# A change to a kernel

A Trainium2 kernel in raw Bass for eight cores. Each change is traced through the code before it is run; then its result is given, and at the end why.

## The inputs

From the reference program:

~~~python
D_MODEL = 1024
BATCH = 1
SEQ = 1024
DEPTH = 1
D_MIX = D_MODEL
CONV_WIDTH = D_MIX // 2
CONV_K = 3
ATTN_HEADS = 8
HEAD_DIM = 64
ATTN_WIDTH = ATTN_HEADS * HEAD_DIM
IDX_HEADS = 8
IDX_DIM = 64
TOPK_MAX = 256
Q_BLOCK = 128
GROUP_DIM = 64
N_GROUPS = D_MIX // GROUP_DIM
NORM_EPS = 1e-6
NEG_INF = -1e30
IN_SPLIT_SIZES = (CONV_WIDTH, CONV_WIDTH, CONV_WIDTH, CONV_WIDTH,
                  ATTN_WIDTH, ATTN_WIDTH, ATTN_WIDTH, ATTN_WIDTH,
                  IDX_HEADS * IDX_DIM, IDX_DIM, IDX_HEADS)
IN_COLS = sum(IN_SPLIT_SIZES)
kernel_name = "hybrid_shortconv_dsa_alibi_adaln"
_drawn_inputs = setup_inputs
def setup_inputs(seed: int = 0) -> dict:
    key = jax.random.key(seed)
    ks = jax.random.split(key, 12)
    f32 = jnp.float32
    x = jax.random.normal(ks[0], (BATCH, SEQ, D_MODEL), f32)
    c = jax.random.normal(ks[1], (BATCH, D_MODEL), f32)
    w_ada = jax.random.normal(ks[2], (DEPTH, D_MODEL, 3 * D_MODEL), f32) * (0.5 * D_MODEL ** -0.5)
    b_ada = jax.random.normal(ks[3], (DEPTH, 3 * D_MODEL), f32) * 0.02
    w_in = jax.random.normal(ks[4], (DEPTH, D_MODEL, IN_COLS), f32) * (D_MODEL ** -0.5)
    conv_w = jax.random.normal(ks[5], (DEPTH, CONV_K, CONV_WIDTH), f32) * (CONV_K ** -0.5)
    conv_b = jax.random.normal(ks[6], (DEPTH, CONV_WIDTH), f32) * 0.02
    idx_k_gain = 1.0 + 0.02 * jax.random.normal(ks[7], (DEPTH, IDX_DIM), f32)
    idx_k_bias = 0.02 * jax.random.normal(ks[8], (DEPTH, IDX_DIM), f32)
    mix_norm_gain = 1.0 + 0.02 * jax.random.normal(ks[9], (DEPTH, D_MIX), f32)
    w_out = jax.random.normal(ks[10], (DEPTH, D_MIX, D_MODEL), f32) * (D_MIX ** -0.5)
    final_gain = 1.0 + 0.02 * jax.random.normal(ks[11], (D_MODEL,), f32)
    return {"x": x, "c": c, "w_ada": w_ada, "b_ada": b_ada, "w_in": w_in,
            "conv_w": conv_w, "conv_b": conv_b, "idx_k_gain": idx_k_gain,
            "idx_k_bias": idx_k_bias, "mix_norm_gain": mix_norm_gain,
            "w_out": w_out, "final_gain": final_gain}
def setup_inputs(seed=0):
    import zlib
    import numpy as np
    out = dict(_drawn_inputs(seed))
    spreads = {}
    factors = {'conv_b': 8.0,
     'idx_k_gain': 4.777,
     'idx_k_bias': 5.523,
     'mix_norm_gain': 8.0,
     'final_gain': 2.824}
    for name, (base, spread) in spreads.items():
        noise = np.random.default_rng([zlib.crc32(name.encode()), seed]).standard_normal(out[name].shape)
        drawn = base * np.exp(spread * noise) if base else spread * noise
        out[name] = __import__('jax').numpy.asarray(drawn.astype(out[name].dtype))
    for name, factor in factors.items():
        out[name] = (out[name] * factor).astype(out[name].dtype)
    return out
~~~

## The kernel

This version passes the check below. Parts that the changes do not touch are left out, as marked.

~~~python
from contextlib import ExitStack
import concourse.bass as bass
from concourse import mybir
CORES = 8
P = 128
S = 1024
DM = 1024
KT = DM // P
NT = S // P
HALF = 512
HD = 64
HEADS = 8
PAIRS = HEADS // 2
GROUPS = HALF // HD
CT = HALF // P
# ... lines 16 to 24 left out
CW = P + HALO
COL = {"cb": 0, "cc": 512, "cx": 1024, "cz": 1536, "q": 2048, "k": 2560, "v": 3072, "az": 3584, "qi": 4096}
COL_KI = 4608
KIW = HD + HEADS
V_C, V_SCALE, V_SHIFT, V_CW, V_CB, V_GAIN, V_KG, V_KB, V_OWN, V_END = 0, 8, 16, 24, 36, 40, 48, 49, 50, 52
# ... lines 30 to 34 left out
ACT = mybir.ActivationFunctionType
# ... lines 36 to 47 stand in the diff
    with ExitStack() as ctx:
        def sb(name, shape, dt, stack=ctx):
# ... lines 50 to 52 left out
        def sem(name):
            return ctx.enter_context(nc.semaphore(name))
        def region(*spec):
# ... lines 56 to 63 stand in the diff
        k_raw, k_sq, z_k, ki_s, qi2, qi_raw, _, over_first = region(
            ("k_raw", [P, S], F32), ("k_sq", [P, NT, HD], F32), ("z_k", [P, NT, HD], F32), ("ki_s", [P, S], F32R),
# ... lines 66 to 75 left out
        _, wki_cat, wki_raw, wi_cat, centre, centre_gain = region(
            ("before_wki", [P, 6 * S], F32), ("wki_cat", [P, KT, P], F32R), ("wki_raw", [P, KT, KIW], F32),
            ("wi_cat", [P, KT, 2 * HEADS], F32R), ("centre", [P, 2, HD], F32), ("centre_gain", [P, P], F32))
        _, k2_raw, k2_hi = region(("before_k2", [P, 4 * S], F32), ("k2_raw", [P, SLAB], F32), ("k2_hi", [P, SLAB], F32R))
        _, k2_lo = region(("before_k2_lo", [P, 4 * S], F32), ("k2_lo", [P, SLAB], F32R))
        k_s = sb("k_s", [P, HEADS, S], F32R)
        (ring_raw,) = region(("ring_raw", [P, SLOTS, SLAB], F32))
        ring_lo = sb("ring_lo", [P, SLOTS, SLAB], F32R)
        ring_hi = sb("ring_hi", [P, SLOTS, SLAB], F32R)
        (h_raw,) = region(("h_raw", [P, KT, 2, CW], F32))
        h_own = sb("h_own", [P, KT, 2, CW], F32R)
# ... lines 87 to 90 left out
        (silu_row,) = region(("silu_row", [P, S], F32))
        z_gate = sb("z_gate", [P, 2, HALF], F32)
        ident = sb("ident", [P, P], F32)
        ones = sb("ones", [P, 1], F32)
        vec = sb("vec", [P, V_END], F32)
# ... lines 96 to 99 left out
        silu_c = sb("silu_c", [P, 3, KT], F32)
        half_gain = sb("half_gain", [P, KT], F32)
# ... lines 102 to 119 left out
        def row(t, r, width=HALF):
# ... lines 121 to 127 left out
        y_sq, y_c, o_raw, tap_out = row(late_a, 0), row(late_a, 4), row(late_a, 5), late_a[:, 3, HALF:HALF + P]
        b_v2, b_v = row(late_a, 3), late_a[:, 5, HALF:S]
        conv_in = late_b[:, 0:2, 0:4 * CW].rearrange("p t (a c n) -> p t a c n", a=2, c=2)
        final_gain, x_own, gate_part, gate_all = (rows2(late_b, r) for r in (0, 2, 4, 6))
        result, scaled, fin_sq = rows2(late_a, 0), rows2(late_a, 2), rows2(late_a, 4)
        ps_l = ps("ps_l", [P, 2, S])
        ps_p = ps("ps_p", [P, 2, HALF])
        ps_m = ps("ps_m", [P, 2, HALF])
        vec_in = sem("vec_in")
        x_loaded = [sem(f"x_loaded{i}") for i in range(KT)]
        ki_in = sem("ki_in")
# ... lines 139 to 142 left out
        late_in = sem("late_in")
        stored = [sem("stored0"), sem("stored1")]
        const_step = sem("const_step")
# ... lines 146 to 150 left out
        silu_spread = sem("silu_spread")
# ... lines 152 to 157 left out
        mod_made = sem("mod_made")
# ... lines 159 to 163 left out
        w_low = sem("w_low")
        w_used = sem("w_used")
# ... lines 166 to 169 left out
        centre_scaled = sem("centre_scaled")
        centre_turned = sem("centre_turned")
        centre_done = sem("centre_done")
# ... lines 173 to 176 left out
        ki_z = sem("ki_z")
        ki_turned = sem("ki_turned")
# ... lines 179 to 183 left out
        k_low = sem("k_low")
        qi_copied = sem("qi_copied")
# ... lines 186 to 200 left out
        gate_added = sem("gate_added")
# ... lines 202 to 209 left out
        u_made = sem("u_made")
# ... lines 211 to 216 left out
        selected = sem("selected")
# ... lines 218 to 225 left out
        var_done = sem("var_done")
# ... lines 227 to 234 stand in the diff
        fin_base = sem("fin_base")
# ... lines 236 to 238 left out
        silu_saved = sem("silu_saved")
        own_scaled = sem("own_scaled")
# ... lines 241 to 247 stand in the diff
        own_low = sem("own_low")
# ... lines 249 to 260 left out
        def loaded(name):
            if name in APART:
                return apart_in[APART.index(name)], 16
            i = PLACE[name]
            return w_loaded[i % SLOTS], 16 * (i // SLOTS + 1)
        def part(ring, name, **shape):
            form = "p (k n) -> p k n" if shape else None
            if name == "k2":
# ... lines 269 to 278 stand in the diff
        def in_halves(t):
            return t.rearrange("p (h n) -> p h n", h=2)
# ... lines 281 to 290 left out
        def cols(half):
            return slice(half * HALF, (half + 1) * HALF)
        def bank_of_v(t):
            return ps_m[:, t, :] if t < 2 else ps_l[:, (t - 2) % 4 // 2, cols(t % 2)]
        def doubled(t):
            return t.rearrange("p (g c n) -> p g c n", c=2, n=HD)
# ... lines 297 to 300 left out
        def groups(t):
            return t.rearrange("p (g n) -> p g n", n=HD)
# ... lines 303 to 306 left out
        def _(sp):
            sp.dma_start(vec[:], vecs).then_inc(vec_in, 16)
            def load_x(kt):
                sp.dma_start(x_in[:, kt, :], xt[:, kt, :]).then_inc(x_loaded[kt], 16)
            def load(name):
                i = PLACE[name]
                if i >= SLOTS:
                    before = STREAM[i - SLOTS]
                    if before in SPLIT:
                        sp.wait_ge(w_used, USED[before] + 1)
                    else:
                        sp.wait_ge(gate_added, int(before[1:]) + 1)
                sp.dma_start(ring_raw[:, i % SLOTS, :], stream[i]).then_inc(w_loaded[i % SLOTS], 16)
            def load_ada(a, kt):
# ... lines 321 to 341 stand in the diff
                sp.dma_start(wv_raw[:, 2 * i:2 * i + 2, :], w_v[:, 2 * i:2 * i + 2, :]).then_inc(v_in[i], 16)
            for name in STREAM[PLACE["k3"] + 1:]:
# ... lines 344 to 360 stand in the diff
            for h in range(2):
                sp.wait_ge(stored[h], 16)
        @block.gpsimd
        def _(pool):
            G = nc.gpsimd
# ... lines 366 to 383 left out
            def slab_low(name):
                pool.wait_ge(w_high, SPLIT[name] + 1)
                G.tensor_tensor(part(ring_lo, name), part(ring_raw, name), part(ring_hi, name).bitcast(F32),
                                ALU.subtract).then_inc(w_low, 1)
# ... lines 388 to 402 left out
            G.affine_select(out=score[:, OWN:S], in_=score[:, OWN:S], compare_op=ALU.is_ge, fill=NEG, base=0,
                            pattern=[[-1, P]], channel_multiplier=1).then_inc(const_done, 1)
# ... lines 405 to 410 stand in the diff
                two = slice(2 * i, 2 * i + 2)
                G.tensor_tensor(wv_lo[:, two, :], wv_raw[:, two, :], wv_hi[:, two, :].bitcast(F32),
                                ALU.subtract).then_inc(wv_low, 1)
# ... lines 414 to 418 left out
            G.memset(gate_part, 0.0).then_inc(gate_cleared, 1)
            G.iota(neg_dist, pattern=[[HALF, 2], [1, HALF]], base=-OWN, channel_multiplier=-1,
                   allow_small_or_imprecise_dtypes=True).then_inc(dist_made, 1)
# ... lines 422 to 428 stand in the diff
                G.tensor_tensor(gate_part, gate_part, part(ring_raw, f"g{k}", k=2, n=HALF), ALU.add).then_inc(gate_added, 1)
# ... lines 430 to 461 left out
            slab_low("cx3")
            conv_taps(1)
# ... lines 464 to 471 stand in the diff
            act.wait_ge(vec_in, 16)
            A.activation(silu_c[:, 0, :], vec[:, V_C:V_C + KT], ACT.Tanh, scale=0.5).then_inc(silu_tanh, 1)
            def square(kt):
                act.wait_ge(x_loaded[kt], 16)
                if kt >= 4:
                    act.wait_ge(x_summed, kt - 3)
                A.activation(sq[:, sq_slot(kt), :], x_in[:, kt, :], ACT.Square).then_inc(x_sq, 1)
            def scaled_high(kt):
                act.wait_ge(mod_made, kt + 1)
                A.activation(h_hi[:, kt, :], x_in[:, kt, :], ACT.Copy, scale=mod[:, 0, kt:kt + 1]).then_inc(h_high, 1)
            def slab_high(name):
                act.wait_ge(*loaded(name))
# ... lines 484 to 506 stand in the diff
            A.activation(root[:, 0, :], ps_m[:, 0, 0:NT], ACT.Sqrt, scale=1.0 / DM, bias=eps[:, 0:1]).then_inc(r_root, 1)
            act.wait_ge(r_spread, 1)
            A.activation(in_halves(r_all[:]), ps_m[:], ACT.Copy).then_inc(r_copied, 1)
# ... lines 510 to 513 left out
            def own_shifted(kt):
                if kt == 0:
                    act.wait_ge(own_scaled, 1)
                act.wait_ge(mod_made, KT + kt + 1)
                A.activation(h_raw[:, kt, 0, :], h_raw[:, kt, 0, :], ACT.Identity, scale=mod[:, 0, kt:kt + 1],
                             bias=mod[:, 1, kt:kt + 1]).then_inc(own_made, 1)
            def turned_high(dst, src, turned, done):
                for half in range(2):
                    act.wait_ge(turned, half + 1)
                    A.activation(dst[:, 2 * half:2 * half + 2, :, 0, :], two_pairs(src, half), ACT.Copy).then_inc(done, 1)
            def values_weight_high(i):
                act.wait_ge(v_in[i], 16)
# ... lines 526 to 549 stand in the diff
            act.wait_ge(ki_var, 1)
            A.activation(root_k[:, 0, :], kvar[:], ACT.Sqrt, scale=1.0 / HD, bias=eps[:, 0:1]).then_inc(ki_root, 1)
            keys_high(0)
            slab_high("k3")
            values_weight_high(0)
            values_weight_high(1)
            act.wait_ge(ki_turned, 1)
            for half in range(2):
                A.activation(ki_s[0:HD, cols(half)], ps_l[0:HD, 0, cols(half)], ACT.Identity,
                             bias=vec[0:HD, V_KB:V_KB + 1]).then_inc(ki_high, 1)
            act.wait_ge(w_used, USED["qi3"] + 1)
            A.activation(doubled(qi_raw[:]), groups(ps_p[:, 0, :]).unsqueeze(2).to_broadcast([P, HEADS, 2, HD]),
                         ACT.Copy).then_inc(qi_copied, 1)
            values_weight_high(2)
            turned_high(qi2, ps_p, qi_turned, qi_high)
            for i in range(HEADS):
                act.wait_ge(scored, i + 1)
                A.activation(bank_of_score(i), bank_of_score(i), ACT.Relu).then_inc(relu_done, 1)
# ... lines 568 to 576 left out
            def value_high(t):
                act.wait_ge(v_mm, t + 1)
                if t == 0:
                    act.wait_ge(rel_added, HEADS)
                A.activation(v_s[:, t, :, 0:HD], groups(bank_of_v(t)), ACT.Copy, scale=root[:, 1, t:t + 1]).then_inc(v_high, 1)
# ... lines 582 to 584 left out
            def gate_slab(k):
                act.wait_ge(*loaded(f"g{k}"))
                A.activation(part(ring_raw, f"g{k}"), part(ring_raw, f"g{k}"), ACT.Copy,
                             scale=silu_c[:, 2, k:k + 1]).then_inc(gate_scaled, 1)
# ... lines 589 to 605 left out
            slab_high("q2")
            act.wait_ge(w_used, USED["cb3"] + 1)
# ... lines 608 to 617 stand in the diff
            act.wait_ge(bv_summed, 1)
            A.activation(b_v2[0:2, :], ps_p[0:2, 0, :], ACT.Copy).then_inc(bv_taken, 1)
# ... lines 620 to 640 left out
            def turned_p_high(h):
                for half in range(2):
                    act.wait_ge(p_turned, 2 * h + half + 1)
# ... lines 644 to 654 stand in the diff
                    last = A.activation(rs[:, 0, 1, h:h + 1], var[:, 1, h:h + 1], ACT.Sqrt, scale=1.0 / HD,
                                        bias=tiny[:, h:h + 1])
                last.then_inc(rs_root, 1)
            def conv_started(t):
                act.wait_ge(u_made, t + 1)
                A.activation(conv_t[:, t * P:(t + 1) * P], u[:, t * CW + 2:t * CW + 2 + P], ACT.Identity,
                             scale=vec[:, V_CW + 2 * CT + t:V_CW + 2 * CT + t + 1],
                             bias=vec[:, V_CB + t:V_CB + t + 1]).then_inc(conv_first, 1)
            for h in range(HEADS):
# ... lines 664 to 666 left out
                if h == 0:
                    slab_high("cc3")
                    slab_high("cx3")
                if h < 2:
# ... lines 671 to 698 stand in the diff
# ... lines 699 to 702 left out
        def _(dve):
# ... lines 704 to 715 left out
            def modulate(a, kt, silu):
                dve.wait_ge(ada_in[kt], 16 * (a + 1))
                V.tensor_tensor_reduce(ada[:, kt, :], ada[:, kt, :], silu, 1.0,
                                       vec[:, (V_SCALE, V_SHIFT)[a] + kt:(V_SCALE, V_SHIFT)[a] + kt + 1],
                                       ALU.mult, ALU.add, mod[:, a, kt:kt + 1]).then_inc(mod_made, 1)
            def sum_square(kt):
                dve.wait_ge(x_sq, kt + 1)
                if kt > 1:
                    dve.wait_ge(x_summed, kt - 1)
                V.tensor_tensor(sq[:, 0, :], sq[:, 0, :], sq[:, sq_slot(kt), :], ALU.add).then_inc(x_summed, 1)
            def scaled_low(kt):
                dve.wait_ge(h_high, kt + 1)
# ... lines 728 to 748 stand in the diff
# ... lines 749 to 753 left out
            def turned_low(dst, src, high, done):
                for half in range(2):
                    dve.wait_ge(high, half + 1)
                    two = slice(2 * half, 2 * half + 2)
                    V.tensor_tensor(dst[:, two, :, 1, :], two_pairs(src, half), dst[:, two, :, 0, :].bitcast(F32),
# ... lines 759 to 788 stand in the diff
# ... lines 789 to 822 left out
            def queries_scaled():
                dve.wait_ge(w_used, USED["q3"] + 1)
                for half in range(2):
                    four = slice(4 * half, 4 * half + 4)
                    V.tensor_tensor(doubled(q_raw[:, half, :]),
# ... lines 828 to 838 stand in the diff
                link(V.tensor_scalar(junk[:], score[:], cand[:, 0:1].bitcast(F32), 0.0, ALU.is_ge, ALU.add,
# ... lines 840 to 908 left out
            def normalise(pr):
# ... lines 910 to 912 left out
                for h in (2 * pr, 2 * pr + 1):
# ... lines 914 to 939 stand in the diff
                    dve.wait_ge(gate_spread, 1)
                    V.tensor_scalar(gate_all, ps_p[:], 1.0, None, ALU.mult).then_inc(gate_copied, 1)
# ... lines 942 to 946 left out
# ... lines 947 to 958 stand in the diff
                dve.wait_ge(out_mm, h + 1)
                link(V.tensor_tensor(result[:, h, :], ps_p[:, h, :], gate_all[:, h, :], ALU.mult))
# ... lines 961 to 972 left out
        def _(pe):
            T = nc.tensor
            pe.wait_ge(const_step, 2)
            pe.wait_ge(silu_done, 1)
            for t in range(KT):
# ... lines 978 to 989 stand in the diff
# ... lines 990 to 996 left out
            def first_keys(c, kt):
                if kt == 0:
                    pe.wait_ge(w_low, SPLIT[f"k{c}"] + 1)
                    if c == 1:
                        pe.wait_ge(centre_done, 1)
                for half in range(2):
# ... lines 1003 to 1027 stand in the diff
                    last.then_inc(x_mm, 1)
            def keys_half(c, half, first=0, last=KT):
                for kt in range(first, last):
                    ins = keys(c, kt, half)
                if half == 1 and last == KT:
                    ins.then_inc(w_used, 1)
            def project_slab(group, i, dst):
                name = f"{group}{i}"
                pe.wait_ge(w_low, SPLIT[name] + 1)
                hi, lo = (part(r, name, k=2, n=HALF) for r in (ring_hi, ring_lo))
                for j in range(2):
                    kt = 2 * i + j
                    T.matmul(dst, own_tok(kt, 1), hi[:, j, :], start=(kt == 0), stop=False)
                    T.matmul(dst, own_tok(kt, 1), lo[:, j, :], start=False, stop=False)
                    last = T.matmul(dst, own_tok(kt, 0), hi[:, j, :], start=False, stop=(kt == KT - 1))
                last.then_inc(w_used, 1)
# ... lines 1044 to 1046 left out
            def turn(dst, src, n=4):
                for t in range(n):
                    last = T.transpose(dst[:, t * P:(t + 1) * P], src[:, t * P:(t + 1) * P], ident[:])
                return last
            def turn_heads(bank, src, half, done):
# ... lines 1052 to 1082 stand in the diff
                dst = ps_p[:, 1, 0:2 * HEADS]
# ... lines 1084 to 1095 stand in the diff
                    pe.wait_ge(k_low, 6)
# ... lines 1097 to 1186 left out
            def weigh(h):
# ... lines 1188 to 1194 left out
                for kt in range(NT):
                    if kt % 4 == 0:
                        pe.wait_ge(pt_low, 2 * h + kt // 4 + 1)
                    for half in range(2):
                        last = T.matmul(dst, pt[:, h % 2, half, kt * P:(kt + 1) * P], v_s[:, kt, h, :],
# ... lines 1200 to 1217 stand in the diff
                    logits(h + 2)
# ... lines 1219 to 1230 left out
                if h == 4:
                    pe.wait_ge(gate_copied, 1)
                    pe.wait_ge(conv_tap, 2 * CT)
                    turn(ps_p[:, 1, :], conv_t).then_inc(conv_turned, 1)
                if h == 7:
                    pe.wait_ge(y_made, 1)
                    turn(ps_p[:, 0, :], y_c).then_inc(y_turned, 1)
            weigh(HEADS - 1)
            pe.wait_ge(y_made, 1 + 4)
            turn(ps_l[:, 1, 0:HALF], y_a, 2).then_inc(y_turned, 1)
            project_out(0)
            project_out(1)
            pe.wait_ge(y_made, 1 + 6)
# ... lines 1244 to 1252 stand in the diff
                project_out(KT - 1, [half])
# ... lines 1254 to 1261 left out
    x2, w, wa, wo = np.asarray(x)[0], tiles(np.asarray(w_in)[0]), tiles(np.asarray(w_ada)[0]), np.asarray(w_out)[0]
# ... lines 1263 to 1281 left out
    both = np.stack([wa_t[DM:2 * DM].reshape(KT, P, DM), wa_t[0:DM].reshape(KT, P, DM)])
# ... lines 1283 to 1293 left out
    for core in range(CORES):
# ... lines 1295 to 1299 left out
    ins = {n: nc.dram_tensor(n, a.shape, F32, kind="ExternalInput").ap() for n, a in maps[0].items()}
# ... lines 1301 to 1305 left out
~~~

## The check

Each version is built for the chip and then run in the instruction-level simulator with its race detector on. The run must end, and the outputs must be finite and agree with the reference within bounds. A version can fail by a data race, a semaphore race, a deadlock, NaN or inf, wrong values, a read of memory that it has not written, or a refusal by the build. The simulator fills memory that was never written with NaN and refuses most reads of bytes that still belong to an earlier tile.

## Change 1, to the kernel above

~~~diff
--- before.py
+++ after.py
@@ -36,12 +36,11 @@
 SLAB = 1024
 SLOTS = 5
 STREAM = (["k0", "k1"] + [f"qi{i}" for i in range(4)] + ["k3"]
-          + [f"{n}{i}" for n in ("az", "cz", "cb", "q", "g") for i in range(4)]
-          + [n for t in range(CT) for n in (f"cc{t}", f"cx{t}")]
-          + [f"g{i}" for i in range(4, KT)] + [f"wo{i}" for i in (0, 1, 2, 3, 4, 7)])
-APART = ["wo5", "wo6"]
+          + [f"{n}{i}" for n in ("az", "cz", "cb", "q") for i in range(4)] + [f"g{i}" for i in range(KT)]
+          + [n for t in range(CT) for n in (f"cc{t}", f"cx{t}")] + [f"wo{i}" for i in range(3)])
+APART = [f"wo{i}" for i in range(3, KT)]
 PLACE = {n: i for i, n in enumerate(STREAM + APART)}
-SPLIT = {n: i for i, n in enumerate([n for n in STREAM if n[0] not in "gw"] + [f"wo{i}" for i in range(KT)])}
+SPLIT = {n: i for i, n in enumerate(n for n in STREAM if n[0] not in "gw")}
 USED = {n: i for i, n in enumerate(["k0", "k1"] + [f"qi{i}" for i in range(4)] + ["k2"] + list(SPLIT)[6:])}
 TAKEN = {1: 0, 0: 1, 2: 2, 3: 3}
 def build(nc, xt, xo, vecs, w_ki, w_ada, w_v, w_k2, stream, gate_bias, fgain_in, out):
@@ -56,8 +55,7 @@
             with ExitStack() as st:
                 return [sb(name, shape, dt, st) for name, shape, dt in spec]
         late_b, late_a = region(("late_b", [P, KT, S], F32), ("late_a", [P, KT, S], F32))
-        _, yt_hi, yt_lo = region(("before_yt", [P, (2 * KT - 2) * S], F32), ("yt_hi", [P, KT, P], F32R),
-                                 ("yt_lo", [P, KT, P], F32R))
+        _, yt = region(("before_yt", [P, (2 * KT - 2) * S], F32), ("yt", [P, KT, P], F32))
         h_both = sb("h_both", [P, 2, KT, S], F32R)
         h_lo, h_hi = h_both[:, 0], h_both[:, 1]
         (x_in,) = region(("x_in", [P, KT, S], F32))
@@ -227,8 +225,7 @@
         rs_root = sem("rs_root")
         y_made = sem("y_made")
         y_turned = sem("y_turned")
-        y_high = sem("y_high")
-        y_low = sem("y_low")
+        y_ready = sem("y_ready")
         out_mm = sem("out_mm")
         out_added = sem("out_added")
         fin_squared = sem("fin_squared")
@@ -241,7 +238,7 @@
         k2_high = sem("k2_high")
         silu_moved = sem("silu_moved")
         k2_low = sem("k2_low")
-        apart_in = [sem("apart_in0"), sem("apart_in1")]
+        apart_in = [sem(f"apart_in{i}") for i in range(len(APART))]
         u_clear = sem("u_clear")
         own_made = sem("own_made")
         own_high = sem("own_high")
@@ -269,10 +266,9 @@
                 slab = (k2_raw if ring is ring_raw else k2_hi if ring is ring_hi else k2_lo)[:]
             elif name in APART:
                 at = APART.index(name)
-                if ring is ring_hi:
-                    return (h_lo[:, 4:6, HALF:S], h_hi[:, 0:2, HALF:S])[at]
-                r = (2, 6)[at]
-                return (late_b if ring is ring_raw else h_lo)[:, r:r + 2, HALF:S]
+                if at == 4:
+                    return late_a[:, KT - 1, :].rearrange("p (k n) -> p k n", k=2)
+                return (late_b[:, 2:4, HALF:S], late_b[:, 4:6, HALF:S], late_b[:, 6:8, HALF:S], late_a[:, 0:2, HALF:S])[at]
             else:
                 slab = ring[:, PLACE[name] % SLOTS, :]
             return slab.rearrange(form, **shape) if form else slab
@@ -321,21 +317,37 @@
                 if a == 1:
                     sp.wait_ge(mod_made, kt + 1)
                 sp.dma_start(ada[:, kt, :], w_ada[a, kt]).then_inc(ada_in[kt], 16)
+            sp.dma_start(wki_raw[:].rearrange("p k n -> p (k n)"), w_ki).then_inc(ki_in, 16)
+            load_ada(0, 0)
             load_x(0)
-            load_ada(0, 0)
-            sp.dma_start(wki_raw[:].rearrange("p k n -> p (k n)"), w_ki).then_inc(ki_in, 16)
             load("k0")
+            load_ada(0, 1)
             load_x(1)
-            load_ada(0, 1)
             load("k1")
-            for kt in range(2, KT):
-                load_x(kt)
-                load_ada(0, kt)
+            load_ada(0, 2)
+            load_x(2)
+            load_ada(0, 3)
+            load_x(3)
+            load_ada(0, 4)
+            load_ada(0, 5)
+            load_x(4)
+            load_ada(0, 6)
+            load_x(5)
+            load_ada(0, 7)
+            load_x(6)
+            load_x(7)
             sp.dma_start(k2_raw[:], w_k2).then_inc(k2_in, 16)
-            for kt in range(KT):
+            for kt in range(3):
                 load_ada(1, kt)
-            for i in range(4):
-                load(f"qi{i}")
+            load("qi0")
+            load_ada(1, 3)
+            load("qi1")
+            load_ada(1, 4)
+            load_ada(1, 5)
+            load("qi2")
+            load_ada(1, 6)
+            load_ada(1, 7)
+            load("qi3")
             load("k3")
             for i in range(4):
                 sp.wait_ge(mod_made, KT + i + 1)
@@ -344,17 +356,17 @@
                 if name == "g0":
                     sp.wait_ge(gate_cleared, 1)
                     sp.dma_start(gate_part[0:1], gate_bias.rearrange("(a h n) -> a h n", a=1, h=2)).then_inc(bias_in, 16)
-                if name == "cx2":
+                if name == "wo0":
                     sp.wait_ge(v_mm, NT)
+                    sp.wait_ge(selected, 1)
                     for at, apart in enumerate(APART):
                         sp.dma_start(part(ring_raw, apart), stream[PLACE[apart]].rearrange("p (k n) -> p k n", k=2)
                                      ).then_inc(apart_in[at], 16)
-                if name == "wo7":
-                    sp.wait_ge(u_made, CT)
-                    sp.dma_start(x_own, xo.rearrange("p (h n) -> p h n", h=2)).then_inc(late_in, 16)
-                    sp.dma_start(final_gain, fgain_in.rearrange("(a h n) -> a h n", a=1, h=2).to_broadcast([P, 2, HALF])
-                                 ).then_inc(late_in, 16)
                 load(name)
+            sp.wait_ge(u_made, CT)
+            sp.dma_start(x_own, xo.rearrange("p (h n) -> p h n", h=2)).then_inc(late_in, 16)
+            sp.dma_start(final_gain, fgain_in.rearrange("(a h n) -> a h n", a=1, h=2).to_broadcast([P, 2, HALF])
+                         ).then_inc(late_in, 16)
             for h in range(2):
                 sp.wait_ge(out_done, h + 1)
                 sp.dma_start(out[:, h * HALF:(h + 1) * HALF], scaled[:, h, :]).then_inc(stored[h], 16)
@@ -405,6 +417,8 @@
             pool.wait_ge(mod_made, KT + 4)
             for i in range(4):
                 slab_low(f"qi{i}")
+            pool.wait_ge(k2_high, 1)
+            G.tensor_tensor(k2_lo[:], k2_raw[:], k2_hi[:].bitcast(F32), ALU.subtract).then_inc(k2_low, 1)
             slab_low("k3")
             for i in range(4):
                 pool.wait_ge(wv_high, i + 1)
@@ -422,7 +436,7 @@
             for i in range(4):
                 slab_low(f"q{i}")
             pool.wait_ge(bias_in, 16)
-            for k in range(KT // 2):
+            for k in range(KT):
                 pool.wait_ge(gate_scaled, k + 1)
                 if k > 0:
                     pool.wait_ge(gate_added, k)
@@ -464,8 +478,6 @@
             for t in range(2, CT):
                 conv_product(t)
                 conv_taps(t)
-            for i in range(KT):
-                slab_low(f"wo{i}")
         @block.scalar
         def _(act):
             A = nc.scalar
@@ -484,23 +496,25 @@
                 A.activation(part(ring_hi, name), part(ring_raw, name), ACT.Copy).then_inc(w_high, 1)
             act.wait_ge(const_step, 1)
             A.activation(tiny[:, 0:1], eps[:], ACT.Sqrt)
-            square(0)
-            act.wait_ge(silu_spread, 1)
-            A.activation(in_halves(silu_row[:]), ps_m[:], ACT.Copy).then_inc(silu_saved, 1)
-            scaled_high(0)
             act.wait_ge(ki_in, 16)
             A.activation(wki_cat[:, :, 0:HD], wki_raw[:, :, 0:HD], ACT.Copy).then_inc(ki_w_high, 1)
             A.activation(wi_cat[:, :, 0:HEADS], wki_raw[:, :, HD:KIW], ACT.Copy).then_inc(ki_w_high, 1)
+            act.wait_ge(silu_spread, 1)
+            A.activation(in_halves(silu_row[:]), ps_m[:], ACT.Copy).then_inc(silu_saved, 1)
+            act.wait_ge(x_loaded[0], 16)
+            scaled_high(0)
             slab_high("k0")
+            square(0)
             square(1)
             scaled_high(1)
             slab_high("k1")
-            for kt in range(2, KT):
+            for kt in range(2, KT - 2):
                 square(kt)
-                if kt < 6:
-                    scaled_high(kt)
-            scaled_high(6)
-            scaled_high(7)
+                scaled_high(kt)
+            square(KT - 2)
+            square(KT - 1)
+            scaled_high(KT - 2)
+            scaled_high(KT - 1)
             act.wait_ge(k2_in, 16)
             A.activation(k2_hi[:], k2_raw[:], ACT.Copy).then_inc(k2_high, 1)
             act.wait_ge(x_mm, 1)
@@ -526,24 +540,27 @@
                 act.wait_ge(mod_made, KT + 4 + i + 1)
                 two = slice(2 * i, 2 * i + 2)
                 A.activation(wv_hi[:, two, :], wv_raw[:, two, :], ACT.Copy).then_inc(wv_high, 1)
-            for kt in range(3):
+            def own_halves_high(a):
+                act.wait_ge(own_made, 4 * a + 4)
+                four = slice(4 * a, 4 * a + 4)
+                A.activation(h_own[:, four, 1, :], h_raw[:, four, 0, :], ACT.Copy).then_inc(own_high, 1)
+            for kt in range(4):
                 own_shifted(kt)
             act.wait_ge(k_raw_made, 1)
             A.activation(ps_l[:, 0, :], silu_row[:], ACT.Copy).then_inc(silu_moved, 1)
-            own_shifted(3)
             slab_high("qi0")
+            own_halves_high(0)
             keys_high(1)
             slab_high("qi1")
             own_shifted(4)
             own_shifted(5)
+            slab_high("qi2")
             own_shifted(6)
             own_shifted(7)
-            act.wait_ge(own_made, KT)
-            A.activation(h_own[:, :, 1, :], h_raw[:, :, 0, :], ACT.Copy).then_inc(own_high, 1)
+            own_halves_high(1)
             A.activation(shift2[:, :, 0], mod[:, 1, :], ACT.Copy).then_inc(shift_high, 1)
             act.wait_ge(ki_bias, 1)
             A.activation(k_raw[0:HD, :], k_raw[0:HD, :], ACT.Identity, bias=b_ki[0:HD, 0:1]).then_inc(ki_copied, 1)
-            slab_high("qi2")
             act.wait_ge(ki_tok, 1)
             A.activation(k_sq[:], ki_parts(0), ACT.Square).then_inc(ki_sq, 1)
             slab_high("qi3")
@@ -608,10 +625,12 @@
             A.activation(c_b[:], ps_p[:, 0, :], ACT.Copy).then_inc(cb_copied, 1)
             slab_high("q3")
             value_high(4)
-            for k in range(KT // 2):
+            for k in range(KT - 3):
+                gate_slab(k)
+            value_high(5)
+            for k in range(KT - 3, KT):
                 gate_slab(k)
             slab_high("cc0")
-            value_high(5)
             slab_high("cx0")
             slab_high("cc1")
             value_high(6)
@@ -644,11 +663,11 @@
                     if h >= 2:
                         act.wait_ge(pv_done, h - 1)
                     A.activation(pt[:, h % 2, 0, cols(half)], ps_l[:, 1, cols(half)], ACT.Copy).then_inc(pt_high, 1)
-            def mixed_high(n, first, last, bank):
+            def mixed(n, first, last, bank):
                 act.wait_ge(y_turned, n + 1)
                 for kt in range(first, last):
-                    A.activation(yt_hi[:, kt, :], bank[:, (kt - first) * P:(kt - first + 1) * P], ACT.Copy,
-                                 scale=half_gain[:, kt:kt + 1]).then_inc(y_high, 1)
+                    A.activation(yt[:, kt, :], bank[:, (kt - first) * P:(kt - first + 1) * P], ACT.Copy,
+                                 scale=half_gain[:, kt:kt + 1]).then_inc(y_ready, 1)
             def attention_root(pr):
                 act.wait_ge(var_done, 2 * (pr + 1) + (1 if pr >= 2 else 0))
                 for h in (2 * pr, 2 * pr + 1):
@@ -671,28 +690,17 @@
                     conv_copy(h + 2)
                 if h < CT:
                     conv_started(h)
-                if h == 3:
-                    slab_high("wo0")
-                    slab_high("wo1")
-                if h == 4:
-                    slab_high("wo2")
-                    slab_high("wo3")
-                if h == 5:
-                    slab_high("wo4")
-                    slab_high("wo5")
                 if h == 6:
                     act.wait_ge(var_done, 1 + 4)
                     A.activation(rs[:, 0, 0, :], var[:, 0, :], ACT.Sqrt, scale=1.0 / HD, bias=eps[:, 0:1]).then_inc(rs_root, 1)
                     attention_root(0)
                     attention_root(1)
-                    slab_high("wo6")
             attention_root(2)
-            mixed_high(0, 0, CT, ps_p[:, 0, :])
-            mixed_high(1, CT, CT + 2, ps_l[:, 1, 0:HALF])
-            slab_high("wo7")
+            mixed(0, 0, CT, ps_p[:, 0, :])
+            mixed(1, CT, CT + 2, ps_l[:, 1, 0:HALF])
             attention_root(3)
-            mixed_high(2, CT + 2, CT + 3, ps_l[:, 1, HALF:])
-            mixed_high(3, CT + 3, KT, ps_m[:, 0, :])
+            mixed(2, CT + 2, CT + 3, ps_l[:, 1, HALF:])
+            mixed(3, CT + 3, KT, ps_m[:, 0, :])
             for h in range(2):
                 act.wait_ge(out_added, h + 1)
                 A.activation(fin_sq[:, h, :], result[:, h, :], ACT.Square, accum_out=fin[:, h:h + 1]).then_inc(fin_squared, 1)
@@ -728,21 +736,29 @@
                 V.scalar_tensor_tensor(h_lo[:, kt, :], x_in[:, kt, :], mod[:, 0, kt:kt + 1], h_hi[:, kt, :].bitcast(F32),
                                        ALU.mult, ALU.subtract).then_inc(h_low, 1)
             silu_bank = ps_m[:].rearrange("p a n -> p (a n)")
-            dve.wait_ge(silu_saved, 1)
+            dve.wait_ge(const_step, 7)
+            V.tensor_scalar(centre_gain[:], centre_gain[:], vec[:, V_KG:V_KG + 1], None, ALU.mult).then_inc(centre_scaled, 1)
+            dve.wait_ge(silu_spread, 1)
             modulate(0, 0, silu_bank)
             scaled_low(0)
-            dve.wait_ge(const_step, 7)
-            V.tensor_scalar(centre_gain[:], centre_gain[:], vec[:, V_KG:V_KG + 1], None, ALU.mult).then_inc(centre_scaled, 1)
-            for kt in range(1, KT):
-                modulate(0, kt, silu_bank if kt < 6 else silu_row[:])
-                if kt < KT - 1:
-                    sum_square(kt)
+            dve.wait_ge(centre_turned, 1)
+            V.tensor_scalar(centre[:, 1, :], ps_p[:, 1, 0:HD], 1.0, None, ALU.mult).then_inc(centre_done, 1)
+            for kt in range(1, 4):
+                modulate(0, kt, silu_bank)
                 scaled_low(kt)
-                if kt == 3:
-                    dve.wait_ge(centre_turned, 1)
-                    V.tensor_scalar(centre[:, 1, :], ps_p[:, 1, 0:HD], 1.0, None, ALU.mult).then_inc(centre_done, 1)
-                if kt == KT - 2:
-                    sum_square(KT - 1)
+                sum_square(kt)
+            modulate(0, 4, silu_bank)
+            modulate(0, 5, silu_bank)
+            scaled_low(4)
+            sum_square(4)
+            modulate(0, 6, silu_bank)
+            scaled_low(5)
+            sum_square(5)
+            modulate(0, 7, silu_bank)
+            sum_square(6)
+            scaled_low(6)
+            sum_square(7)
+            scaled_low(7)
             def keys_scaled(c):
                 dve.wait_ge(w_used, USED[f"k{c}"] + 1)
                 V.tensor_tensor(bank_of_k(c), bank_of_k(c), in_halves(r_all[:]), ALU.mult).then_inc(k_scaled, 1)
@@ -759,30 +775,34 @@
                                     ALU.subtract).then_inc(done, 1)
             def shift(kt, silu=silu_row[:]):
                 modulate(1, kt, silu)
+            def own_halves_low(a):
+                dve.wait_ge(own_high, a + 1)
+                four = slice(4 * a, 4 * a + 4)
+                V.tensor_tensor(h_own[:, four, 0, :], h_raw[:, four, 0, :], h_own[:, four, 1, :].bitcast(F32),
+                                ALU.subtract).then_inc(own_low, 1)
             shift(0)
-            shift(1)
             dve.wait_ge(r_root, 1)
             V.reciprocal(root[:, 1, :], root[:, 0, :]).then_inc(r_inverse, 1)
-            dve.wait_ge(k2_high, 1)
-            V.tensor_tensor(k2_lo[:], k2_raw[:], k2_hi[:].bitcast(F32), ALU.subtract).then_inc(k2_low, 1)
+            shift(1)
             shift(2)
+            shift(3)
             dve.wait_ge(r_copied, 1)
             V.tensor_tensor(h_raw[:, :, 0, :], x_in[:, :, OWN - HALO:S],
                             r_all[:, OWN - HALO:S].unsqueeze(1).to_broadcast([P, KT, CW]), ALU.mult).then_inc(own_scaled, 1)
             dve.wait_ge(ki_mm, 1)
             dve.wait_ge(own_scaled, 1)
             V.tensor_tensor(k_raw[:], ps_l[:, 0, :], r_all[:], ALU.mult).then_inc(k_raw_made, 1)
-            shift(3)
             keys_scaled(1)
             dve.wait_ge(silu_moved, 1)
-            for kt in range(4, KT):
-                shift(kt, ps_l[:, 0, :])
+            shift(4, ps_l[:, 0, :])
+            shift(5, ps_l[:, 0, :])
             keys_low(1)
+            own_halves_low(0)
+            shift(6, ps_l[:, 0, :])
+            shift(7, ps_l[:, 0, :])
             dve.wait_ge(ki_bias_mm, 1)
             V.tensor_scalar(b_ki[0:HD, :], ps_l[0:HD, 0, 0:1], 1.0, None, ALU.mult).then_inc(ki_bias, 1)
-            dve.wait_ge(own_high, 1)
-            V.tensor_tensor(h_own[:, :, 0, :], h_raw[:, :, 0, :], h_own[:, :, 1, :].bitcast(F32),
-                            ALU.subtract).then_inc(own_low, 1)
+            own_halves_low(1)
             keys_scaled(0)
             dve.wait_ge(ki_sq, 1)
             V.tensor_reduce(kvar[:], k_sq[:], axis=mybir.AxisListType.X, op=ALU.add).then_inc(ki_var, 1)
@@ -828,11 +848,6 @@
                                     groups(ps_p[:, 1, :])[:, four, :].unsqueeze(2).to_broadcast([P, 4, 2, HD]),
                                     head_scale[:, four].unsqueeze(2).unsqueeze(3).to_broadcast([P, 4, 2, HD]),
                                     ALU.mult).then_inc(q_scaled, 1)
-            def gate_sum(k):
-                dve.wait_ge(*loaded(f"g{k}"))
-                dve.wait_ge(gate_added, k)
-                V.scalar_tensor_tensor(gate_part, part(ring_raw, f"g{k}", k=2, n=HALF), silu_c[:, 2, k:k + 1], gate_part,
-                                       ALU.mult, ALU.add).then_inc(gate_added, 1)
             link(V.memset(cand[:], 0))
             def bisect(i):
                 junk = over_first if i <= 2 else over
@@ -914,26 +929,14 @@
                     at = slice(h * HD, (h + 1) * HD)
                     V.scalar_tensor_tensor(y_a[:, at], o_raw[:, at], rs[:, 1, 1, h:h + 1], z_gate[:, 0, at], ALU.mult,
                                            ALU.mult).then_inc(y_made, 1)
-            def mixed_low(first, last, bank):
-                dve.wait_ge(y_high, last)
-                for kt in range(first, last):
-                    V.scalar_tensor_tensor(yt_lo[:, kt, :], bank[:, (kt - first) * P:(kt - first + 1) * P],
-                                           half_gain[:, kt:kt + 1], yt_hi[:, kt, :].bitcast(F32), ALU.mult,
-                                           ALU.subtract).then_inc(y_low, 1)
             value_low(7)
             turned_low(q2, ps_m, q_high, q_low)
             mask(0)
             mask(1)
-            gate_sum(4)
             for h in range(HEADS):
                 turned_p_low(h)
                 if h + 2 < HEADS:
                     mask(h + 2)
-                if h == 0:
-                    gate_sum(5)
-                if h == 1:
-                    gate_sum(6)
-                    gate_sum(7)
                 if h in (2, 4):
                     sum_out(h // 2 - 1)
                 if h == 3:
@@ -947,12 +950,8 @@
             normalise(0)
             normalise(1)
             normalise(2)
-            mixed_low(0, CT, ps_p[:, 0, :])
             sum_out(3)
-            mixed_low(CT, CT + 2, ps_l[:, 1, 0:HALF])
-            mixed_low(CT + 2, CT + 3, ps_l[:, 1, HALF:])
             normalise(3)
-            mixed_low(CT + 3, KT, ps_m[:, 0, :])
             dve.wait_ge(late_in, 32)
             dve.wait_ge(gate_copied, 1)
             for h in range(2):
@@ -978,12 +977,15 @@
                 last = T.matmul(ps_m[:, t // 4, t % 4 * P:(t % 4 + 1) * P], silu_c[:, 2, t:t + 1].to_broadcast([P, P]),
                                 ident[:], start=True, stop=True)
             last.then_inc(silu_spread, 1)
-            def keys(c, kt, half):
+            def keys(c, kt, half, parts=(0, 1)):
                 hi, lo = (part(r, f"k{c}", k=KT, n=P)[:, kt, :] for r in (ring_hi, ring_lo))
                 dst = bank_of_k(c)[:, half, :]
-                T.matmul(dst, hi, h_hi[:, kt, cols(half)], start=(kt == 0), stop=False)
-                T.matmul(dst, hi, h_lo[:, kt, cols(half)], start=False, stop=False)
-                return T.matmul(dst, lo, h_hi[:, kt, cols(half)], start=False, stop=(kt == KT - 1))
+                if 0 in parts:
+                    T.matmul(dst, hi, h_hi[:, kt, cols(half)], start=(kt == 0), stop=False)
+                    ins = T.matmul(dst, hi, h_lo[:, kt, cols(half)], start=False, stop=False)
+                if 1 in parts:
+                    ins = T.matmul(dst, lo, h_hi[:, kt, cols(half)], start=False, stop=(kt == KT - 1))
+                return ins
             def index_key(kt):
                 if kt == 0:
                     pe.wait_ge(ki_w_low, 1)
@@ -1003,25 +1005,21 @@
                     last = keys(c, kt, half)
                 if kt == KT - 1:
                     last.then_inc(w_used, 1)
+            pe.wait_ge(centre_scaled, 1)
+            T.transpose(ps_p[:, 1, 0:HD], centre_gain[0:HD, :], ident[0:HD, 0:HD]).then_inc(centre_turned, 1)
             for kt in range(KT):
                 index_key(kt)
                 first_keys(0, kt)
-                if kt == 0:
-                    pe.wait_ge(centre_scaled, 1)
-                    T.transpose(ps_p[:, 1, 0:HD], centre_gain[0:HD, :], ident[0:HD, 0:HD]).then_inc(centre_turned, 1)
                 if kt == KT - 1:
                     pe.wait_ge(r_inverse, 1)
                     for t in range(NT):
                         last = T.matmul(ps_m[:, t // 4, t % 4 * P:(t % 4 + 1) * P],
                                         root[:, 1, t:t + 1].to_broadcast([P, P]), ident[:], start=True, stop=True)
                     last.then_inc(r_spread, 1)
-                if kt == 1:
-                    first_keys(1, 0)
-                if kt >= 1:
-                    first_keys(1, kt)
-                if kt == 6:
+                first_keys(1, kt)
+                if kt == KT - 2:
                     pe.wait_ge(x_summed, KT - 1)
-                    pe.wait_ge(mod_made, 6)
+                    pe.wait_ge(mod_made, KT)
                     pe.wait_ge(silu_saved, 1)
                     for t in range(NT):
                         last = T.matmul(ps_m[:, 0, t:t + 1], sq[:, 0, t * P:(t + 1) * P], ones[:, 0:1], start=True, stop=True)
@@ -1052,31 +1050,32 @@
                 for h in range(4):
                     last = T.transpose(bank[:, half, h * P:(h + 1) * P], src[:, half, h * P:(h + 1) * P], ident[:])
                 last.then_inc(done, 1)
+            def keys_parts(c, half, which, first=0, last=KT):
+                for kt in range(first, last):
+                    ins = keys(c, kt, half, (which,))
+                return ins
             pe.wait_ge(r_copied, 1)
-            pe.wait_ge(k2_low, 1)
-            keys_half(2, 0)
-            keys_half(2, 1, 0, 2)
+            pe.wait_ge(k2_high, 1)
+            keys_parts(2, 0, 0)
+            keys_parts(2, 1, 0, 0, 4)
+            pe.wait_ge(own_low, 1)
+            pe.wait_ge(k_low, 2)
+            project_slab("qi", 0, ps_p[:, 0, :])
+            project_slab("qi", 1, ps_p[:, 0, :])
             pe.wait_ge(mod_made, 2 * KT)
             pe.wait_ge(k_raw_made, 1)
             for kt in range(KT):
                 last = T.matmul(ps_l[0:HD, 0, 0:1], wki_raw[:, kt, 0:HD], mod[:, 1, kt:kt + 1], start=(kt == 0),
                                 stop=(kt == KT - 1))
             last.then_inc(ki_bias_mm, 1)
-            keys_half(2, 1, 2, 4)
+            keys_parts(2, 1, 0, 4, 6)
+            pe.wait_ge(own_low, 2)
+            project_slab("qi", 2, ps_p[:, 0, :])
             pe.wait_ge(ki_copied, 1)
             for t in range(NT):
                 last = T.matmul(ps_l[:, 0, t * P:(t + 1) * P], k_raw[:, t * P:(t + 1) * P],
                                 centre[:].rearrange("p a n -> p (a n)"), start=True, stop=True)
             last.then_inc(ki_tok, 1)
-            pe.wait_ge(own_low, 1)
-            pe.wait_ge(k_low, 2)
-            project_slab("qi", 0, ps_p[:, 0, :])
-            project_slab("qi", 1, ps_p[:, 0, :])
-            project_slab("qi", 2, ps_p[:, 0, :])
-            pe.wait_ge(ki_z, 1)
-            for t in range(NT):
-                last = T.transpose(ps_l[0:HD, 0, t * P:(t + 1) * P], z_k[:, t, :], ident[:])
-            last.then_inc(ki_turned, 1)
             project_slab("qi", 3, ps_p[:, 0, :])
             pe.wait_ge(ki_w_low, 2)
             for kt in range(KT):
@@ -1084,12 +1083,19 @@
                 T.matmul(dst, own_tok(kt, 1), wi_cat[:, kt, :], start=(kt == 0), stop=False)
                 last = T.matmul(dst[:, 0:HEADS], own_tok(kt, 0), wi_cat[:, kt, 0:HEADS], start=False, stop=(kt == KT - 1))
             last.then_inc(wi_mm, 1)
-            keys_half(2, 1, 4, 5)
+            keys_parts(2, 1, 0, 6, 8)
+            pe.wait_ge(k2_low, 1)
+            keys_parts(2, 0, 1, 0, 4)
             pe.wait_ge(qi_copied, 1)
             turn_heads(ps_p, in_halves(qi_raw[:]), 0, qi_turned)
             pe.wait_ge(wi_taken, 1)
             turn_heads(ps_p, in_halves(qi_raw[:]), 1, qi_turned)
-            keys_half(2, 1, 5, KT)
+            pe.wait_ge(ki_z, 1)
+            for t in range(NT):
+                last = T.transpose(ps_l[0:HD, 0, t * P:(t + 1) * P], z_k[:, t, :], ident[:])
+            last.then_inc(ki_turned, 1)
+            keys_parts(2, 0, 1, 4, KT)
+            keys_parts(2, 1, 1).then_inc(w_used, 1)
             def value_passes(t):
                 if t == 0:
                     pe.wait_ge(wv_low, 4)
@@ -1200,18 +1206,13 @@
                                         start=(kt == 0 and half == 0), stop=(kt == NT - 1 and half == 1))
                 last.then_inc(pv_done, 1)
             def project_out(kt, halves=(0, 1)):
-                pe.wait_ge(w_low, SPLIT[f"wo{kt}"] + 1)
-                pe.wait_ge(y_low, max(kt + 1, CT))
-                hi, lo = (part(r, f"wo{kt}", k=2, n=HALF) for r in (ring_hi, ring_lo))
+                pe.wait_ge(*loaded(f"wo{kt}"))
+                pe.wait_ge(y_ready, kt + 1)
+                slab = part(ring_raw, f"wo{kt}", k=2, n=HALF)
                 for half in halves:
-                    dst = ps_p[:, half, :]
-                    T.matmul(dst, yt_hi[:, kt, :], hi[:, half, :], start=(kt == 0), stop=False)
-                    T.matmul(dst, yt_hi[:, kt, :], lo[:, half, :], start=False, stop=False)
-                    last = T.matmul(dst, yt_lo[:, kt, :], hi[:, half, :], start=False, stop=(kt == KT - 1))
+                    last = T.matmul(ps_p[:, half, :], yt[:, kt, :], slab[:, half, :], start=(kt == 0), stop=(kt == KT - 1))
                     if kt == KT - 1:
                         last.then_inc(out_mm, 1)
-                if kt < KT - 1 and halves[-1] == 1:
-                    last.then_inc(w_used, 1)
             for h in range(HEADS):
                 turn_p(h)
                 if h + 2 < HEADS:
@@ -1244,9 +1245,9 @@
             turn(ps_l[:, 1, HALF:], y_a[:, 2 * P:], 1).then_inc(y_turned, 1)
             project_out(2)
             project_out(CT - 1)
-            project_out(CT)
             pe.wait_ge(y_made, 1 + 8)
             turn(ps_m[:, 0, :], y_a[:, 3 * P:], 1).then_inc(y_turned, 1)
+            project_out(CT)
             project_out(CT + 1)
             for half in range(2):
                 project_out(KT - 2, [half])
~~~

### Trace

1. Hunks in order.
 - Tables: STREAM ends with g0–g7, cc/cx, wo0–wo2; APART becomes wo3–wo7; wo leaves SPLIT.
 - `yt` (F32) replaces `yt_hi`/`yt_lo`; `y_ready` replaces `y_high`/`y_low`; five `apart_in` semaphores.
 - `part`: new homes for the APART slabs in late_b and late_a.
 - SP: DMA order; APART loads at wo0 behind `v_mm` and `selected`; x_own and final_gain after the loop.
 - Pool: `k2_lo`; eight gate additions; no wo lows.
 - ACT: start-up order; own halves in two; `mixed` replaces `mixed_high`.
 - DVE: `silu_spread` replaces the wait on `silu_saved`; modulate/scale/sum order; own halves; gate sums and `mixed_low` gone.
 - PE: `keys` with parts, centre transpose first, k2 in pieces, single-pass `project_out`, `project_out(CT)` moved.

2. Slots. STREAM has 7+16+8+8+3 = 42 names: q at 19–22, g at 23–30, cc0 at 31, cx3 at 38, wo0 at 39. Does each refill wait for the right reader? g5 (28) replaces g0 and waits `gate_added` 1; cc0 (31) replaces g3 and waits 4; wo0 (39) replaces STREAM[34] = cx1, which is in SPLIT, and waits `w_used`. wo2 (41) replaces cx2 at 36. `load` closes this.

3. Gate sums. ACT runs `gate_slab(0..4)`, value 5, then `gate_slab(5..7)`. g5 needs `gate_added` 1, which Pool gives after q3's low part and `gate_scaled` 1. Both precede on ACT's queue (`slab_high("q3")`), so no cycle appears there. `gate_added` now has Pool alone as its incrementer.

4. Homes of the late slabs. late_b and late_a together are 16 rows of S, the size of `h_both`, which the printed region scheme suggests lies over them. yt starts at row 14, late_a row 6, and fills 1024 words. wo7 sits in late_a row 7, so it misses yt. wo3–wo6 take columns HALF:S of late_b rows 2–7 and late_a rows 0–1; `y_sq = row(late_a, 0)` defaults to width HALF, and tap_out and b_v are in rows 3 and 5. The loads wait `v_mm` NT and `selected`. Lines 121–127 are left out, so other residents cannot be listed.

5. Squares and sums. ACT: `square(6)` waits x_summed 3, `square(7)` waits 4. DVE has done sum 4 after `scaled_low(4)`, which needs h_high 5, and `scaled_high(4)` precedes `square(6)`. `sum_square(6)` needs x_sq 7, available; `scaled_low(6)` needs h_high 7, given after `square(7)`. No cycle. PE at kt = 6 waits x_summed 7 and mod_made 8, so the last modulate has read `ps_m` before PE overwrites it.

6. Start of DVE. Removed: `dve.wait_ge(silu_saved, 1)`. Added: `dve.wait_ge(silu_spread, 1)`, then `modulate(0, 0, silu_bank)`, which reads all of `ps_m`. ACT, behind the same `silu_spread`, runs `A.activation(in_halves(silu_row[:]), ps_m[:], ACT.Copy).then_inc(silu_saved, 1)`. Does anything order the two reads? `modulate` waits only `ada_in[0]`, a DMA; ACT's copy waits `ki_in` and `silu_spread`. Nothing does. The Trainium skill's PSUM page says VectorE and ScalarE accessing one bank × quadrant at once collide, reads against reads included. Both instructions cover banks of `ps_m` on all partitions. This is an unordered bank conflict by that page, though whether a detector reports read against read is not shown.
 `silu_row` itself is read first in `shift(0)`. DVE has by then waited for `h_high`, issued after the copy on ACT's strict FIFO, so that suspicion is weaker.

7. Own halves. ACT's `own_halves_high(0)` waits own_made 4; DVE's `own_halves_low(0)` waits own_high 1 and the second waits 2. PE starts qi0 and qi1 (kt 0–3) behind own_low 1, and qi2, qi3 (kt 4–7) behind 2. The indices 4a..4a+4 agree. `shift(4..7)` on DVE come before the second half is needed by ACT: `own_shifted(6)` needs mod_made 15, and DVE reaches `shift(6)` after own_high 1, which ACT gives before `own_shifted(4)`. No cycle.

8. k2 parts. PE does part 0 (hi) for both halves, then part 1 (lo) after k2_low. Start falls on kt = 0 part 0, stop on kt = 7 part 1, and `keys_parts(2, 1, 1).then_inc(w_used, 1)` gives one increment. USED places k2 after qi3; qi3's increment precedes it on PE. The order matches. `k2_lo` is made by Pool from `k2_raw` and `k2_hi`, all SBUF, after k2_high.

9. Output projection counts. `mixed` increments `y_ready` once per kt: 4, then 6, 7, 8. `project_out(kt)` waits kt+1. yt and the slab are both F32, and the passing kernel's F32 `wki_raw` matmul has the same dtype. Each of kt 0–7 is called once per half, start at 0 and stop at 7.

10. The destination banks. PE at h = 7 does `turn(ps_p[:, 0, :], y_c).then_inc(y_turned, 1)`, four transposes filling ps_p bank 0. ACT `mixed(0, 0, CT, ps_p[:, 0, :])` reads it in four instructions: columns 0:128, 128:256, 256:384, 384:512, each incrementing `y_ready`. PE's `project_out(0)` writes `T.matmul(ps_p[:, half, :], yt[:, kt, :], ...)`; with half = 0 and kt = 0 it writes all 512 columns of that same bank, start=True.
 Question: is ACT's last read of columns 128:512 ordered before this write? The removed wait was `pe.wait_ge(y_low, max(kt + 1, CT))`, that is 4 at kt = 0. The new wait is `pe.wait_ge(y_ready, kt + 1)`, that is 1. After y_ready 1, three ACT reads are outstanding.

11. Other orders on that path. PE waits `y_made` 5 before it: a DVE count for the attention rows, fed by `attention_root(0)` and `(1)`, which ACT issues before `mixed`. It does not imply y_ready 4. `loaded("wo0")` is a DMA whose waits are v_mm, selected and w_used. PE's `turn(ps_l[:, 1, 0:HALF], y_a, 2)` lies between but waits only for y_made. None waits for the ACT reads kt = 1, 2, 3, so the matmul write and those reads are unordered. Even without byte overlap they would share bank and quadrants; here the bytes overlap too, and a late read would take projection sums in place of y_c.

12. Remaining places. The later turns use `ps_l[:, 1, ...]` and `ps_m[:, 0, :]`, which `project_out` does not write, and ps_p bank 1 is freed earlier by conv's readers. The defect is confined to bank 0 at kt = 0.

13. Weighing. Two unordered pairs stand. ACT and DVE reading `ps_m` at start-up comes first in time but is read against read. PE's write of ps_p bank 0 against ACT's reads in `mixed(0, ...)` is a plain write-after-read with no covering wait on any path, and holds on every schedule. Wrong values could also follow, but a race detector should report the unordered access first. The forecast is a data race.

Verdict before the run: it fails with a data race (chance of passing: 4 in 100).

### Result

The version failed with a data race.

~~~text
PsumBankConflict: PSUM bank conflict (core 0): DVE READ(ps_m) and the earlier Activation READ(ps_m) both use PSUM bank 6, partitions 0-31, and nothing orders them: the earlier instruction is Activation instruction #5 and engine DVE is only synchronized with Activation instructions through #1.
Prior Instruction I-448 : ACT Activation wait:S[silu_spread]>=1 out=[dt.float32@silu_row_set:[[1024, 128], [1, 1024]]] in=[dt.float32@ps_m_set:[[1024, 128], [1, 1024]], 0, 1, 0] func=ActivationFunctionType.Copy  update:S[silu_saved]++1
Current Instruction I-805 : DVE TENSOR_TENSOR_REDUCE wait:S[ada_in0]>=16 out=[dt.float32@ada_set:[[8192, 128], [1, 1024]], dt.float32@mod_set:[[16, 128], [1, 1]]] in=[dt.float32@ada_set:[[8192, 128], [1, 1024]], dt.float32@ps_m_set:[[1024, 128], [1, 1024]], dt.float32@vec_set+8:[[52, 128], [1, 1]], 1] isa_opcode=174 verify=True op_name=TENSOR_TENSOR_REDUCE rd1_en=True subdim=0 shape=CustomDveShape.TTSS imm2=0.0 row=1 perf_max=0 stateful=False 
~~~

## Trying a fix

Step 6: I-805 is `modulate(0, 0, silu_bank)`, I-448 ACT's `silu_saved` copy, #5; DVE knows ACT only through #1, hence the conflict in bank 6. DVE must wait for `silu_saved`. Step 10's `y_ready` wait needs four. Also, PE awaits `qi_copied` before giving `ki_turned`, which ACT awaits first: deadlock.

~~~diff
--- before.py
+++ after.py
@@ -739,5 +739,5 @@
             dve.wait_ge(const_step, 7)
             V.tensor_scalar(centre_gain[:], centre_gain[:], vec[:, V_KG:V_KG + 1], None, ALU.mult).then_inc(centre_scaled, 1)
-            dve.wait_ge(silu_spread, 1)
+            dve.wait_ge(silu_saved, 1)
             modulate(0, 0, silu_bank)
             scaled_low(0)
@@ -1087,12 +1087,12 @@
             pe.wait_ge(k2_low, 1)
             keys_parts(2, 0, 1, 0, 4)
+            pe.wait_ge(ki_z, 1)
+            for t in range(NT):
+                last = T.transpose(ps_l[0:HD, 0, t * P:(t + 1) * P], z_k[:, t, :], ident[:])
+            last.then_inc(ki_turned, 1)
             pe.wait_ge(qi_copied, 1)
             turn_heads(ps_p, in_halves(qi_raw[:]), 0, qi_turned)
             pe.wait_ge(wi_taken, 1)
             turn_heads(ps_p, in_halves(qi_raw[:]), 1, qi_turned)
-            pe.wait_ge(ki_z, 1)
-            for t in range(NT):
-                last = T.transpose(ps_l[0:HD, 0, t * P:(t + 1) * P], z_k[:, t, :], ident[:])
-            last.then_inc(ki_turned, 1)
             keys_parts(2, 0, 1, 4, KT)
             keys_parts(2, 1, 1).then_inc(w_used, 1)
@@ -1208,5 +1208,5 @@
             def project_out(kt, halves=(0, 1)):
                 pe.wait_ge(*loaded(f"wo{kt}"))
-                pe.wait_ge(y_ready, kt + 1)
+                pe.wait_ge(y_ready, max(kt + 1, CT))
                 slab = part(ring_raw, f"wo{kt}", k=2, n=HALF)
                 for half in halves:
~~~

`silu_saved` follows ACT's copy, which needs nothing from DVE's later queue, so the wait orders the reads without a cycle. Four `y_ready` counts cover every ACT read of `ps_p` bank 0. With `ki_turned` given before PE waits for `qi_copied`, ACT can proceed; `ki_z` needed no later PE work in the passing kernel. The risk left is in unprinted lines: other residents of the late slabs' homes, and waits that counted on the removed DVE steps. Chance of passing: 66 in 100.

The patched version passed the check.

The pass confirms that the three hunks together leave no reported conflict or deadlock; none was tested alone, and the patched version was not run on a chip. The waits cure both PSUM faults, and the moved transposes break the printed cycle between PE and ACT. Given up are the overlap of DVE's first modulation with ACT's copy, and of `project_out(0)` to `project_out(2)` with the later reads of `mixed(0, ...)`. The rest of the change stays.

## Why change 1 failed

The rule is the bank rule, given by the message and by the PSUM page of the Trainium skill: two engines may not use one bank and quadrant at once, reads against reads included. In the passing kernel DVE's wait on `silu_saved` ordered the pair.

The second fault falls under the same rule, and there the bytes overlap too: a write has to be ordered after another engine's earlier reads in its bank and quadrants. The wait for `max(kt + 1, CT)` counts of `y_low` had covered that, because DVE's `mixed_low` waited for `y_high` first. The third rule is that two in-order queues must not each wait for a count that the other gives later; PE's transposes for `ki_turned` had stood before its wait on `qi_copied`.

A run on a chip would be harmed if the two reads overlap: the same page measured ScalarE-read against VectorE-read raising the collision error, with colliding readers mostly getting wrong data. This kernel was not run on a chip.

The trace in hindsight. The forecast was right. Step 6 found the reported pair, but step 13 ranked the step 10 pair above it. The result settles step 6's doubt whether a detector reports read against read: it does.

Step 12 is false: "The defect is confined to bank 0 at kt = 0". The fault of step 10 also stands at kt = 1 and 2: `project_out(1)` and `project_out(2)` wait only for `y_ready` 2 and 3, and write the same bank while later reads of `mixed(0, ...)` may be outstanding.

Steps 10 and 11 named that second fault from the code. The failing run stopped before it, so no run shows it alone; the patched version does not have it, since `project_out` now waits for at least `CT` counts of `y_ready`.

Step 4 rested partly on left-out lines and a guess at the region scheme. The pass of the patched version, which keeps those homes, brought no fault there to light.

The trace missed a third fault, so step 13's weighing of two is incomplete. Step 8 followed the k2 parts and their counts but not the transposes moved among them: those that give `ki_turned` went behind `pe.wait_ge(qi_copied, 1)`, while ACT waits for `ki_turned` before the copy that gives `qi_copied`. By the printed code that is a deadlock. The failing run stopped before it as well; the patched version puts the transposes back ahead of that wait.

To carry over. When a wait moves from a semaphore that marks another engine's read as finished to the one that released that read, check whether both engines now read the same PSUM bank and quadrant with nothing ordering them; two reads are enough for a conflict. When a block moves past a wait on one queue, check that the other engine does not need the block's count before it can give the awaited one.
